# A change to a kernel

A Trainium2 kernel in raw Bass. Each change is traced through the code before it is run; then its result is given, and at the end why.

## The inputs

From the reference program:

~~~python
D_MODEL = 1024
BATCH = 1
SEQ = 512
DEPTH = 2
DEC_BATCH = 8
DEC_SEQ = 4
PAST_LEN = 4096
PAGE_SIZE = 128
N_EVEN = (DEPTH + 1) // 2
N_ODD = DEPTH // 2
D_A = D_MODEL // 2
CONV_W = 31
D_B = D_MODEL // 2
POOL_WINDOWS = (2, 4, 8, 16)
N_POOL_GROUPS = len(POOL_WINDOWS)
POOL_G = D_B // N_POOL_GROUPS
MAX_WIN = max(POOL_WINDOWS)
D_C = D_MODEL
H_C = 8
DH_C = D_C // H_C
CHUNK = 128
D_FF = 4 * D_MODEL
N_MOD = 6
EPS = 1e-6
kernel_name = "hybrid_conv_pool_gmlp_decoder_step"
_drawn_inputs = setup_inputs
def setup_inputs(seed: int = 0) -> dict:
    key = jax.random.key(seed)
    ks = iter(jax.random.split(key, 40))
    f32 = jnp.float32
    nrm = lambda shape, s: jax.random.normal(next(ks), shape, f32) * s
    gain = lambda shape: 1.0 + nrm(shape, 0.1)
    return {
        "x_prompt": nrm((BATCH, SEQ, D_MODEL), 1.0),
        "x_sample": nrm((DEC_BATCH, DEC_SEQ, D_MODEL), 1.0),
        "c_prompt": nrm((BATCH, D_MODEL), 1.0),
        "c_sample": nrm((DEC_BATCH, D_MODEL), 1.0),
        "state_conv": nrm((N_EVEN, DEC_BATCH, CONV_W - 1, D_A), 0.5),
        "state_pool": nrm((N_EVEN, DEC_BATCH, MAX_WIN - 1, D_B), 1.0),
        "w_ada": nrm((DEPTH, D_MODEL, N_MOD * D_MODEL), 0.5 * D_MODEL ** -0.5),
        "b_ada": nrm((DEPTH, N_MOD * D_MODEL), 0.1),
        "g_mix": gain((DEPTH, D_MODEL)),
        "g_ffn": gain((DEPTH, D_MODEL)),
        "w_in_ab": nrm((N_EVEN, D_MODEL, 2 * D_A + D_B), D_MODEL ** -0.5),
        "w_dw": nrm((N_EVEN, CONV_W, D_A), CONV_W ** -0.5),
        "b_dw": nrm((N_EVEN, D_A), 0.02),
        "g_conv_ln": gain((N_EVEN, D_A)),
        "b_conv_ln": nrm((N_EVEN, D_A), 0.02),
        "w_pool": nrm((N_EVEN, N_POOL_GROUPS, POOL_G, POOL_G), POOL_G ** -0.5),
        "s_pool": gain((N_EVEN, D_B)),
        "w_out_ab": nrm((N_EVEN, D_A + D_B, D_MODEL), (D_A + D_B) ** -0.5),
        "w_in_c": nrm((N_ODD, D_MODEL, 2 * D_C), D_MODEL ** -0.5),
        "g_v_ln": gain((N_ODD, D_C)),
        "b_v_ln": nrm((N_ODD, D_C), 0.02),
        "w_spatial": nrm((N_ODD, H_C, CHUNK, CHUNK), CHUNK ** -0.5),
        "b_spatial": gain((N_ODD, H_C, CHUNK)),
        "w_out_c": nrm((N_ODD, D_C, D_MODEL), D_C ** -0.5),
        "w_ffn1": nrm((DEPTH, D_MODEL, D_FF), D_MODEL ** -0.5),
        "w_ffn2": nrm((DEPTH, D_FF, D_MODEL), D_FF ** -0.5),
        "g_final": gain((D_MODEL,)),
    }
def setup_inputs(seed=0):
    import zlib
    import numpy as np
    out = dict(_drawn_inputs(seed))
    spreads = {}
    factors = {'b_dw': 8.0, 'g_conv_ln': 3.177, 'b_conv_ln': 23.103, 'b_v_ln': 2.96, 's_pool': 2.822}
    for name, (base, spread) in spreads.items():
        noise = np.random.default_rng([zlib.crc32(name.encode()), seed]).standard_normal(out[name].shape)
        drawn = base * np.exp(spread * noise) if base else spread * noise
        out[name] = __import__('jax').numpy.asarray(drawn.astype(out[name].dtype))
    for name, factor in factors.items():
        out[name] = (out[name] * factor).astype(out[name].dtype)
    return out
~~~

## The kernel

This version passes the check below. Parts that the changes do not touch are left out, as marked.

~~~python
from contextlib import ExitStack
import concourse.bass as bass
from concourse import mybir
ALU = mybir.AluOpType
ACT = mybir.ActivationFunctionType
F32 = mybir.dt.float32
F32R = mybir.dt.float32r
AX_X = mybir.AxisListType.X
P = 128
D = 1024
KT = D // P
SEQ, BATCH_S, SEQ_S = 512, 8, 4
HP, HB = SEQ // 2, BATCH_S // 2
HS = HB * SEQ_S
HALF = HP + HS
TOK = 2 * HALF
NS = BATCH_S * SEQ_S
DA = D // 2
AT = DA // P
TAPS = 31
# ... lines 21 to 23 left out
FF = 4 * D
QUARTERS = FF // D
HEADS = 8
CHUNK = 128
CHUNKS = SEQ // CHUNK
# ... lines 29 to 31 left out
BN = 256
RAW = 4
PAIRS = 4
PE_TAPS = 22
CONV_STEPS = (AT - 1) * (TAPS + 1) + TAPS - PE_TAPS + 2
IN_AB = (("value", 0), ("gate", 0), ("value", 2), ("gate", 2), ("pool", 0), ("pool", 2))
# ... lines 38 to 40 left out
DIAGS = 8
OUT_BLOCKS = D // BN
FFN_BLOCKS = 2 * OUT_BLOCKS
# ... lines 44 to 50 stand in the diff
    def step(self, instruction):
        instruction.then_inc(self.sem, 1)
        self.n += 1
# ... lines 54 to 56 left out
def plan():
# ... lines 58 to 60 left out
    def tiles(*names):
        for n in names:
            assert n not in tile
            tile[n] = len(tile_list)
            tile_list.append(n)
    tile_list = []
    def load(name, is_block):
        nonlocal blocks, chunks
        item[name] = len(order)
        if is_block:
            block[name] = blocks
            blocks += 1
            order.append(("block", blocks))
        elif name[3] < CPM - 1:
            chunks += 1
            order.append(("ada", chunks))
        else:
            order.append(("tile", tile[name[:3]]))
    def load_ada(layer, i):
        for c in range(CPM):
            load(("ada", layer, i, c), False)
    tiles("vec", "cT")
    tiles(*[("x", k) for k in range(KT)])
    tiles(("ada", 0, SH1), ("stat", 0))
    tiles(*[("conv_hist", j) for j in range(AT)], "pool_hist", ("ada", 0, SC1))
    for b, (kind, m) in enumerate(IN_AB):
# ... lines 87 to 94 stand in the diff
            tiles(("stat", 1))
# ... lines 96 to 106 stand in the diff
    load(("in_ab", 0), True)
    load_ada(0, SC1)
    load(("in_ab", 1), True)
    for b in range(2, MIX_BLOCKS_IN):
        load(("in_ab", b), True)
        if b - 1 in MOD_AFTER:
            load_ada(0, MOD_AFTER[b - 1])
# ... lines 114 to 122 stand in the diff
                load(("ffn", layer, q, j), True)
# ... lines 124 to 135 stand in the diff
                load(("out_c", b), True)
    last = {("in_ab", b): tile[(kind, m + 1)] for b, (kind, m) in enumerate(IN_AB)}
    for b in range(OUT_BLOCKS):
        last[("in_v", b)] = tile[("v_sample", b)]
# ... lines 140 to 143 left out
def hybrid_decoder_step(nc, I, O):
    tile_of, item_of, block_of, last_tile_of, order = plan()
    ctx = ExitStack()
    with ctx:
        def sb(name, shape, dt=F32, where=ctx):
            return where.enter_context(nc.sbuf_tensor(name, shape, dt))
# ... lines 150 to 152 left out
        act_hi = sb("act_hi", [P, KT, 2, HALF], F32R)
        act_lo = sb("act_lo", [P, KT, 2, HALF], F32R)
        in_s_hi = sb("in_s_hi", [P, KT, NS], F32R)
        in_s_lo = sb("in_s_lo", [P, KT, NS], F32R)
        w_hi = sb("w_hi", [P, 2, KT, BN], F32R)
        w_lo = sb("w_lo", [P, 2, KT, BN], F32R)
# ... lines 159 to 183 left out
        g_mix_v = vec[:, 0:2 * KT].rearrange("p (l k) -> p l k", l=2)
# ... lines 185 to 211 left out
        with ExitStack() as zone:
            f_hi = sb("f_hi", [P, KT, 2, HALF], F32R, where=zone)
            f_lo = sb("f_lo", [P, KT, 2, HALF], F32R, where=zone)
# ... lines 215 to 258 left out
        psum_free = [sem(f"psum_free{i}") for i in range(PAIRS)]
# ... lines 260 to 269 left out
        piece_ready, piece_hi, piece_lo = sem("piece_ready"), sem("piece_hi"), sem("piece_lo")
# ... lines 271 to 280 left out
        NORM_UNITS = 2 * KT
# ... lines 282 to 284 left out
        U_FFN0 = U_FFN_IN0 + NORM_UNITS
        U_ODD_IN = U_FFN0 + QUARTERS * KT
# ... lines 287 to 291 left out
        ADDS = LAST + len(HALF_ADDS)
        G_EVEN = 0
        G_FFN0 = ADDS
        G_ODD = G_FFN0 + (QUARTERS - 1) * KT + ADDS
# ... lines 296 to 301 left out
        def _(sp):
# ... lines 303 to 309 left out
            def load(name, src, shape):
                i = item_of[name]
                buffer_free(i)
                dst = raw[:, i % RAW, :].rearrange(shape[0], **shape[1])
                sp.dma_start(dst, src).then_inc(raw_full[i % RAW], 16)
            def load_block(name, w, rows, cols):
                load(name, w[rows:rows + D, cols:cols + BN].rearrange("(k p) n -> p k n", p=P),
                     ("p (k n) -> p k n", {"k": KT}))
            def load_ada(layer, i):
                for c in range(CPM):
                    load(("ada", layer, i, c),
                         I["w_ada"][layer, 2 * P * c:2 * P * (c + 1), i * D:(i + 1) * D].rearrange("(k p) n -> p k n", p=P),
                         ("p (k n) -> p k n", {"k": 2}))
            def load_ffn(layer, modulation):
                w1, w2 = I["w_ffn1"][layer], I["w_ffn2"][layer]
                first = item_of[("ffn", layer, 0, 1)] - 1
# ... lines 326 to 330 left out
                full(sp, tile_of[("ada", 1, modulation)])
# ... lines 332 to 344 left out
            sp.dma_start(c_rows[0:1, :], I["c_prompt"]).then_inc(c_loaded, 16)
            sp.dma_start(c_rows[1:NCOND, :], I["c_sample"]).then_inc(c_loaded, 16)
            sp.dma_start(x_rows[:, :, :], I["x_prompt"][0].rearrange("(c p) d -> p c d", p=P)).then_inc(x_loaded, 16)
            sp.dma_start(xs_rows[:, :, :], I["x_sample"].rearrange("(h b) t d -> (b t) h d", h=2)).then_inc(x_loaded, 16)
# ... lines 349 to 362 left out
            sp.dma_start(O["new_conv_sample"][0, :, 0:keep, :], I["state_conv"][0, :, SEQ_S:HIST, :]).then_inc(out_stored, 16)
            keep_p = PHIST - SEQ_S
            sp.dma_start(O["new_pool_sample"][0, :, 0:keep_p, :], I["state_pool"][0, :, SEQ_S:PHIST, :]).then_inc(out_stored, 16)
# ... lines 366 to 374 stand in the diff
            sp.dma_start(O["new_conv_sample"][0, :, keep:HIST, :], conv_state_rows[:, 1, :]).then_inc(out_stored, 16)
# ... lines 376 to 392 stand in the diff
                load_block(("out_c", b), I["w_out_c"][0], 0, b * BN)
            sp.wait_ge(v_ready, CHUNKS + 1)
            sp.dma_start(O["new_v_sample"][0].rearrange("b t d -> (b t) d"), v_s[:, :]).then_inc(out_stored, 16)
            load_ffn(1, GT2)
# ... lines 397 to 403 left out
            sp.wait_ge(rows_stored, 16 * (CHUNKS + 1))
        @block.gpsimd
        def _(pool):
# ... lines 407 to 418 left out
            for i, w in enumerate(WINDOWS):
                full = own.step(g.memset(inv_count[:, i, :], 1.0 / w))
                own.after(full)
                for t in range(w - 1):
                    last = own.step(g.memset(inv_count[:, i, t:t + 1], 1.0 / (t + 1)))
# ... lines 424 to 448 left out
            def convolve_samples(j):
# ... lines 450 to 455 left out
                have, half = TAPS, 16
                while half:
# ... lines 458 to 460 left out
                    have, half = half, half // 2
# ... lines 462 to 515 left out
            freed(pool, tile_of["ws"])
# ... lines 517 to 520 left out
        def _(pe):
# ... lines 522 to 527 left out
            def product(out, left, right, start, stop):
                for n, (a, b) in enumerate(((0, 0), (0, 1), (1, 0))):
                    mm = nc.tensor.matmul(out, left[a], right[b], start=start and n == 0, stop=stop and n == 2,
                                          skip_group_check=True)
                return mm
            def block_product(b, t, hi, lo, units, k_order=range(KT), first=True, last=True, half=None, norm=None,
                              per_b=None, per_t=None, per_u=None):
# ... lines 535 to 560 left out
            def named_block(name, t_name, hi, lo, units, k_order=range(KT), first=True, last=True, half=None, norm=None):
                block_product(block_of[name], tile_of[t_name], hi, lo, units, k_order, first, last, half, norm)
# ... lines 563 to 565 left out
            def stat_of_half(nth, h):
                t = tile_of[("stat", nth)]
                out = take(t)
                pe.wait_ge(ss_added, sums_before(nth) + ADDS - 2 * (1 - h))
                mm = nc.tensor.matmul(out[:, h, 0:HALF], ones_d[:, :], ss[:, h, :], start=True, stop=True)
                mm.then_inc(psum_full[t % PAIRS] if h else stat_half, 1)
            def ada(layer, i):
                t = tile_of[("ada", layer, i)]
                out = take(t)
                for c in range(CPM):
                    it = item_of[("ada", layer, i, c)]
                    pe.wait_ge(raw_full[it % RAW], 16 * (it // RAW + 1))
                    chunk = raw[:, it % RAW, :].rearrange("p (k j g f) -> p k g j f", k=2, g=4, f=32)
                    for kk in range(2):
                        k = 2 * c + kk
                        for grp in range(4):
                            mm = nc.tensor.matmul(out[32 * grp:32 * grp + 32, 0, 0:2 * P], cT[:, k, :], chunk[:, kk, grp],
                                                  start=(k == 0), stop=(k == KT - 1), skip_group_check=True)
                    if c < CPM - 1:
                        mm.then_inc(ada_used, 1)
                give(t, mm)
            def stat(t, ones, count):
# ... lines 588 to 591 left out
                give(t, mm)
            def quarter(layer, q, units_in, units, norm=None, per=None):
                b0, t0 = block_of[("ffn", layer, q, 0)], tile_of[("ffn", layer, q, 0)]
                per_b = None if per is None else per * FFN_BLOCKS
                per_t = None if per is None else per * (2 * FFN_BLOCKS // PAIRS)
                for half in range(2):
                    for j in range(2):
                        block_product(b0 + j, t0 + 2 * j, act_hi, act_lo, None if j else units_in, half=half, per_b=per_b,
                                      per_t=per_t)
                for j in range(2, OUT_BLOCKS):
                    block_product(b0 + j, t0 + 2 * j, act_hi, act_lo, None, per_b=per_b, per_t=per_t)
                for j in range(OUT_BLOCKS, FFN_BLOCKS):
                    for half in range(2) if norm and j == FFN_BLOCKS - 1 else (None,):
                        block_product(b0 + j, t0 + 2 * j, f_hi, f_lo, None if j > OUT_BLOCKS else units, half=half,
                                      norm=norm if half is not None else None, per_b=per_b, per_t=per_t,
                                      per_u=None if per is None else per * KT)
            def ffn(layer, units_in, units, norm):
                with pe.Fori(0, QUARTERS - 1) as q:
                    quarter(layer, 0, units_in, units, per=q)
                quarter(layer, QUARTERS - 1, units_in, units + (QUARTERS - 1) * KT, norm=norm)
# ... lines 612 to 635 left out
            stat(tile_of[("stat", 0)], ones_d, KT)
# ... lines 637 to 649 left out
            for half in range(2):
                for b in range(2):
                    named_block(("in_ab", b), IN_AB[b], act_hi, act_lo, None if b else U_MIX_IN, half=half)
            for b, name in enumerate(IN_AB):
                if b >= 2:
# ... lines 655 to 660 stand in the diff
            for tap in range(PE_TAPS):
                pe.wait_ge(diag_ready, tap + 1)
                for h in range(2):
# ... lines 664 to 666 left out
                mm.then_inc(diag_used if tap < PE_TAPS - 1 else psum_full[tile_of["conv_pe"] % PAIRS], 1)
            pe.wait_ge(pool_w_loaded, 16)
            for i in range(AT):
                out = take(tile_of[("pool_mix", i)])
# ... lines 671 to 673 left out
                give(tile_of[("pool_mix", i)], mm)
            out = take(tile_of["conv_state"])
# ... lines 676 to 679 left out
            give(tile_of["conv_state"], mm)
            out = take(tile_of["pool_state"])
# ... lines 682 to 684 left out
            give(tile_of["pool_state"], mm)
            out = take(tile_of["conv_mean"])
            pe.wait_ge(conv_s_ready, AT)
            for n, j in enumerate((*range(1, AT), 0)):
                pe.wait_ge(conv_step, j * (TAPS + 1) if j else CONV_STEPS)
                for h in range(2):
# ... lines 691 to 697 stand in the diff
                for h in range(2):
                    mm = nc.tensor.matmul(out[:, h, 0:HALF], ones_a[:, :], channel_squares[:, j, h, :], start=(j == 0),
                                          stop=(j == AT - 1), skip_group_check=True)
            give(tile_of["conv_var"], mm)
# ... lines 702 to 704 left out
            for b in range(2):
                named_block(("out_ab", b), ("out_ab", 2 * b), act_hi, act_lo, None if b else U_MIX_OUT + AT, convolved,
                            first=False)
            ada(1, MOD_IN_OUT[1])
            for b in range(2, OUT_BLOCKS):
                if b < OUT_BLOCKS - 1:
# ... lines 711 to 728 stand in the diff
                if chunks[-1] == CHUNKS - 1:
                    give(t, mm)
            def v_samples(b):
                blk, t = block_of[("in_v", b)], tile_of[("v_sample", b)]
                out = take(t)
                pe.wait_ge(in_s_ready, 2)
                for k in range(KT):
# ... lines 736 to 757 stand in the diff
            give(tile_of["rep"], mm)
            pe.wait_ge(v_ready, CHUNKS + 1)
            freed(pe, tile_of["rep"])
            for h in range(HEADS):
                out = take(tile_of[("spatial", h)])
# ... lines 763 to 769 left out
                give(tile_of[("spatial", h)], mm)
            for b in range(OUT_BLOCKS):
                if b < OUT_BLOCKS - 1:
# ... lines 773 to 779 stand in the diff
            for c in range(CHUNKS):
                pe.wait_ge(y_ready, KT * (1 + c // 2))
                out = take(tile_of[("y", c)])
# ... lines 783 to 794 left out
        def _(act):
            own = Own(act, act_step)
            squares = [0]
            def weights_hi(b, i, t_used=None, per_b=None, per_i=None, per_t=None):
                def at(n, per):
                    return n if per is None else per + n
                act.wait_ge(raw_full[i % RAW], at(16 * (i // RAW + 1), per_i))
                if per_b is not None:
                    full(act, t_used, per_t)
                elif b >= 2:
                    full(act, last_tile_of[b - 2])
                nc.scalar.activation(w_hi[:, b % 2, :, :].rearrange("p k n -> p (k n)"), raw[:, i % RAW, :],
                                     ACT.Copy).then_inc(w_hi_ready, 1)
            def named_hi(name):
                weights_hi(block_of[name], item_of[name])
# ... lines 810 to 830 left out
            def norm_pieces_hi(layer, sh, unit, nth, second, adds=None):
                act.wait_ge(scale_ready, nth + 1)
                for i in range(NORM_UNITS + 1):
                    h, k = divmod(i, KT)
                    n = unit + i
                    if adds is not None and i == SQUARES_AT:
                        square_halves(adds, 1)
                    if adds is not None and i == ROOT_AT:
                        root_of_half(nth, 1)
                    if i == SECOND_AT:
                        named_hi(second)
                    if i < NORM_UNITS:
                        act.wait_ge(xr_ready, nth * NORM_UNITS + i + 1)
                        if n >= 4:
                            act.wait_ge(piece_lo, max(n - 3, unit))
                        own.step(nc.scalar.activation(half_slot(piece, n)[:, 0:HP], half_slot(work, i)[:, 0:HP], ACT.Identity,
                                                      bias=mod[:, layer, sh, k, 0:1], scale=scale[:, k, 0:1]))
                    if i:
                        own.after(own.n - 1 if i < NORM_UNITS else own.n)
                        act.wait_ge(piece_ready, n)
                        h, k = divmod(i - 1, KT)
                        nc.scalar.activation(act_hi[:, k, h], half_slot(piece, n - 1), ACT.Copy).then_inc(piece_hi, 1)
# ... lines 853 to 856 left out
                t = tile_of[("stat", nth)]
# ... lines 858 to 862 left out
            def relu(t, n, per_t=None, per_u=None):
                full(act, t, per_t)
                act.wait_ge(piece_ready, n - 1 if per_u is None else per_u + (n - 1))
                nc.scalar.activation(work[:, n % 2], pair(t)[:, :, 0:HALF], ACT.Relu).then_inc(psum_free[t % PAIRS], 1)
            def quarter(layer, q, units, adds=None, per=None, last=False, following=None):
                b0, i0, t0 = (block_of[("ffn", layer, q, 0)], item_of[("ffn", layer, q, 1)] - 1, tile_of[("ffn", layer, q, 0)])
                per_b = None if per is None else per * FFN_BLOCKS
                per_i = None if per is None else per * (16 * FFN_BLOCKS // RAW)
# ... lines 871 to 876 stand in the diff
                    if j < OUT_BLOCKS:
                        for m in range(2 * j, 2 * j + 2):
                            relu(t0 + m, units + m, per_t, per_u)
                            if m:
# ... lines 881 to 890 stand in the diff
                done = (QUARTERS - 1) * KT
                quarter(layer, QUARTERS - 1, units + done, adds + done, last=True, following=following)
                square_halves(adds + done, 0)
# ... lines 894 to 899 left out
            act.dma_start(vec_rows[0:16, 0, :], I["g_mix"].rearrange("l (k p) -> (l k) p", p=P)).then_inc(vec_loaded, 16)
            act.dma_start(vec_rows[16:32, 0, :], I["g_ffn"].rearrange("l (k p) -> (l k) p", p=P)).then_inc(vec_loaded, 16)
            act.dma_start(vec_rows[32:40, 0, :], I["g_final"].rearrange("(k p) -> k p", p=P)).then_inc(vec_loaded, 16)
            for i, name in enumerate(("b_dw", "g_conv_ln", "b_conv_ln", "s_pool")):
                act.dma_start(vec_rows[40 + 4 * i:44 + 4 * i, 0, :],
                              I[name][0].rearrange("(k p) -> k p", p=P)).then_inc(vec_loaded, 16)
            act.dma_start(vec_rows[0:NB_ADA, 1, :], I["b_ada"].rearrange("l (k p) -> (l k) p", p=P)).then_inc(vec_loaded, 16)
            act.dma_start(vec_rows[0:NTAP, 2, :], I["w_dw"][0].rearrange("t (j p) -> (t j) p", p=P)).then_inc(vec_loaded, 16)
            act.dma_start(w_pool_sb[:, :, :], I["w_pool"][0].rearrange("g i o -> i g o")).then_inc(pool_w_loaded, 16)
# ... lines 909 to 931 left out
            root(tile_of[("stat", 0)])
# ... lines 933 to 944 left out
            for b in range(MIX_BLOCKS_IN):
                if b:
                    named_hi(("in_ab", b + 1) if b + 1 < MIX_BLOCKS_IN else ("out_ab", 0))
                kind, first = IN_AB[b]
# ... lines 949 to 973 left out
            t = tile_of["conv_pe"]
# ... lines 975 to 977 left out
                t, n = tile_of[("pool_mix", g)], U_MIX_OUT + g
# ... lines 979 to 994 left out
                    freed(act, tile_of["conv_mean"])
                nc.scalar.activation(flat(channel_squares[:, j]), flat(acc[:, j]), ACT.Square).then_inc(channel_sq, 1)
            root(tile_of["conv_var"])
# ... lines 998 to 1014 left out
                            square_x(m, adds + m)
                square_halves(adds, 0)
# ... lines 1017 to 1033 stand in the diff
                        full(act, t)
                        nc.scalar.activation(u[:, m], pair(t)[:, :, 0:HALF], ACT.Copy).then_inc(psum_free[t % PAIRS], 1)
                else:
                    if b == 0:
                        t = tile_of["ws"]
                        full(act, t)
                        nc.scalar.activation(ws_t.rearrange("p (a h) t -> p a (h t)", a=2), pair(t), ACT.Copy)\
                          .then_inc(psum_free[t % PAIRS], 1)
                    t = tile_of[("v", b)]
                    full(act, t)
                    nc.scalar.activation(v[:, :, b * BN:(b + 1) * BN].rearrange("p (a c) n -> p a c n", a=2),
                                         pair(t).rearrange("p a (c n) -> p a c n", n=BN), ACT.Copy).then_inc(psum_free[t % PAIRS], 1)
                    t = tile_of[("v_sample", b)]
# ... lines 1047 to 1053 stand in the diff
                    rows, src = (NS, v_s[:, :]) if c == CHUNKS else (P, v[:, c, :])
                    nc.scalar.activation((sq, work)[c % 2][0:rows].rearrange("p i h t -> p (i h t)")[:, 0:D], src,
                                         ACT.Square).then_inc(v_sq, 1)
                    act.wait_ge(v_var, c + 1)
                    nc.scalar.activation(lnst[0:rows, c, 2:3], lnst[0:rows, c, 1:2], ACT.Sqrt, bias=eps[0:rows, 0:1],
                                         scale=1.0 / D).then_inc(v_root, 1)
# ... lines 1060 to 1085 left out
        def _(dve):
# ... lines 1087 to 1090 left out
            def weights_lo(b, i, per_b=None):
                dve.wait_ge(w_hi_ready, b + 1 if per_b is None else per_b + (b + 1))
                dv.tensor_tensor(w_lo[:, b % 2, :, :].rearrange("p k n -> p (k n)"), raw[:, i % RAW, :],
                                 w_hi[:, b % 2, :, :].rearrange("p k n -> p (k n)").bitcast(F32), ALU.subtract)\
                  .then_inc(w_lo_ready, 1)
            def named_lo(name):
                weights_lo(block_of[name], item_of[name])
# ... lines 1098 to 1100 left out
            def piece_to_lo(dst_lo, dst_hi, n, per=None):
                dve.wait_ge(piece_hi, n + 1 if per is None else per + (n + 1))
                dv.tensor_tensor(flat(dst_lo), flat(piece[:, n % 2]), flat(dst_hi).bitcast(F32), ALU.subtract)\
                  .then_inc(piece_lo, 1)
# ... lines 1105 to 1130 left out
                    dv.tensor_copy(lnst[:, 0, 3:4], eps[:, :]).then_inc(psum_free[tile_of[("stat", nth)] % PAIRS], 1)
# ... lines 1132 to 1135 left out
            def modulation(layer, i):
                t = tile_of[("ada", layer, i)]
                full(dve, t)
                own.after(own.n)
                dv.transpose(mod_t.rearrange("p k c -> p (k c)"), pair(t)[:, 0, 0:2 * P]).then_inc(psum_free[t % PAIRS], 1)
                freed(dve, t)
                own.step(dv.tensor_tensor(mod[:, layer, i], mod_t[:, :, 0:NCOND],
                                          b_ada_v[:, layer, i, :].unsqueeze(2).broadcast_to([P, KT, NCOND]), ALU.add))
            def norm_pieces(layer, sc, gains, unit, nth, second, adds_halves=None, filler=None):
# ... lines 1145 to 1172 left out
            def gated_add(a, m, t, layer, gate, per_a=None, per_t=None):
# ... lines 1174 to 1186 left out
                dv.tensor_tensor(tmp, sample(pair(t)), per_seq(gates), ALU.mult).then_inc(psum_free[t % PAIRS], 1)
                freed(dve, t, per_t)
                dv.tensor_tensor(sample(x[:, m]), sample(x[:, m]), tmp, ALU.add).then_inc(x_sample_done, 1)
            def gated_add_halves(a0, t0, layer, gate, number):
                def step(h):
                    for i in range(2 * h, 2 * h + 2):
# ... lines 1193 to 1199 left out
                        dve.wait_ge(x_sample_done, a)
                        dv.scalar_tensor_tensor(x[:, m, h, 0:HP], pair(t)[:, h, 0:HP], gates[:, 0:1], x[:, m, h, 0:HP],
                                                ALU.mult, ALU.add).then_inc(x_prompt_done, 1)
                        tmp = gated_s[:, a % 2, 0:HS].rearrange("p (b t) -> p b t", t=SEQ_S)
                        mult = dv.tensor_tensor(tmp, sample_half(pair(t), h), per_seq_half(gates, h), ALU.mult)
                        if h:
                            dve_freed = mult.then_inc(psum_free[t % PAIRS], 1)
                            freed(dve, t)
                        else:
                            own.after(own.step(mult))
                        dv.tensor_tensor(sample_half(x[:, m], h), sample_half(x[:, m], h), tmp, ALU.add)\
                          .then_inc(x_sample_done, 1)
                return step
            def quarter(layer, units, a0, q=0, per=None, last=False, following=None):
                b0, i0, t0 = (block_of[("ffn", layer, q, 0)], item_of[("ffn", layer, q, 1)] - 1, tile_of[("ffn", layer, q, 0)])
                per_b = None if per is None else per * FFN_BLOCKS
# ... lines 1216 to 1221 stand in the diff
                            piece_free(n, per_u)
                            freed(dve, t0 + m, per_t)
                            dv.tensor_tensor(flat(piece[:, n % 2]), flat(work[:, n % 2]), flat(work[:, n % 2]), ALU.mult)\
                              .then_inc(piece_ready, 1)
                            if m:
                                piece_to_lo(f_lo[:, m - 1], f_hi[:, m - 1], n - 1, per_u)
                        else:
                            if m == KT:
                                piece_to_lo(f_lo[:, KT - 1], f_hi[:, KT - 1], units + KT - 1, per_u)
                            if last and m >= KT + LAST:
                                continue
# ... lines 1233 to 1240 stand in the diff
                with dve.Fori(0, QUARTERS - 1) as q:
                    quarter(layer, units, a0, per=q)
                done = (QUARTERS - 1) * KT
                quarter(layer, units + done, a0 + done, q=QUARTERS - 1, last=True, following=following)
                step = gated_add_halves(a0 + done + LAST, tile_of[("ffn", layer, QUARTERS - 1, KT + LAST)], layer, GT2, number)
                step(0)
                sum_squares_of_half(0)
                if following:
                    named_lo(following)
                return step
# ... lines 1251 to 1277 left out
            inverse_root(tile_of[("stat", 0)], 1)
# ... lines 1279 to 1284 left out
            def convolve(count):
                for _ in range(count):
# ... lines 1287 to 1296 left out
                        freed(dve, tile_of["conv_pe"])
# ... lines 1298 to 1306 left out
                    if nth == 0:
                        dv.tensor_scalar(dst, src, w, b_dw_v[:, j:j + 1], ALU.mult, ALU.add).then_inc(conv_step, 1)
                    elif nth == 1:
                        dv.tensor_scalar(dst, src, w, None, ALU.mult).then_inc(conv_step, 1)
                    else:
                        dv.scalar_tensor_tensor(dst, src, w, dst, ALU.mult, ALU.add).then_inc(conv_step, 1)
            for b in range(MIX_BLOCKS_IN):
                if b:
                    named_lo(("in_ab", b + 1) if b + 1 < MIX_BLOCKS_IN else ("out_ab", 0))
                kind, first = IN_AB[b]
                for m in range(first, first + 2) if kind == "gate" else ():
# ... lines 1318 to 1320 left out
                    dv.tensor_tensor(a_ext[:, m, HIST:HIST + SEQ].rearrange("p (h t) -> p h t", h=2), prompt(pair(t_a)),
                                     prompt(work[:, m % 2]), ALU.mult).then_inc(a_ready, 1)
                    dve.wait_ge(a_ready, m + 1)
                    dv.tensor_tensor(a_ext_s[:, m, :, HIST:HIST + SEQ_S].rearrange("p (h b) t -> p h b t", h=2),
                                     sample(pair(t_a)), sample(work[:, m % 2]), ALU.mult).then_inc(psum_free[t_a % PAIRS], 1)
                    freed(dve, t_a)
                if b >= 1:
# ... lines 1328 to 1333 stand in the diff
                piece_to_lo(act_lo[:, AT + g], act_hi[:, AT + g], U_MIX_OUT + g)
                convolve(2)
            dve.wait_ge(conv_step, CONV_STEPS)
            t = tile_of["conv_mean"]
            full(dve, t)
# ... lines 1339 to 1345 stand in the diff
            for j in range(AT + 2):
                if j < AT:
                    if j >= 2:
                        dve.wait_ge(silu_ready, j - 1)
                    dv.tensor_tensor(flat(work[:, j % 2]), flat(acc[:, j]), flat(rstd), ALU.mult).then_inc(norm_ready, 1)
                if 0 < j <= AT:
# ... lines 1352 to 1355 left out
                    dv.tensor_tensor(flat(piece[:, n % 2]), flat(acc[:, j - 1]), flat(sq[:, (j - 1) % 2]), ALU.mult)\
                      .then_inc(piece_ready, 1)
                if j > 1:
                    piece_to_lo(act_lo[:, j - 2], act_hi[:, j - 2], U_MIX_OUT + AT + j - 2)
# ... lines 1360 to 1368 stand in the diff
                own.step(dv.reduce_sum(lnst[0:rows, c, 0:1], src, AX_X))
                own.after(own.n)
                own.step(dv.tensor_scalar(lnst[0:rows, c, 0:1], lnst[0:rows, c, 0:1], 1.0 / D, None, ALU.mult))
                own.after(own.n)
                dv.tensor_scalar(src, src, lnst[0:rows, c, 0:1], None, ALU.subtract).then_inc(v_centred, 1)
# ... lines 1374 to 1377 left out
                dv.tensor_copy(lnst[0:rows, c, 3:4], lnst[0:rows, c, 1:2]).then_inc(v_var, 1)
                dve.wait_ge(v_root, c + 1)
                own.step(dv.reciprocal(lnst[0:rows, c, 2:3], lnst[0:rows, c, 2:3]))
                own.after(own.n)
                own.step(dv.scalar_tensor_tensor(src, src, lnst[0:rows, c, 2:3], g_v[0:rows, :], ALU.mult, ALU.mult))
# ... lines 1383 to 1398 stand in the diff
                mm = dv.tensor_tensor(
                    ws_seq[:, h],
                    pair(t)[0:NS, 0, h * SEQ_S:(h + 1) * SEQ_S].unsqueeze(1).broadcast_to([NS, BATCH_S, SEQ_S]),
# ... lines 1402 to 1404 left out
                else:
                    mm.then_inc(psum_free[t % PAIRS], 1)
# ... lines 1407 to 1409 left out
                t = tile_of[("spatial", h)]
# ... lines 1411 to 1428 left out
            halves = project("out_c", G_ODD, 1, 2, ("ffn", 1, 0, 0))
            inverse_root_of_half(3, 0)
            norm_pieces(1, SC2, g_ffn_v[:, 1, :], U_FFN_IN1, 3, ("ffn", 1, 0, 1), halves, lambda: modulation(1, GT2))
            halves = ffn(1, U_FFN1, G_FFN1, 3)
# ... lines 1433 to 1465 left out
~~~

## The check

Each version is built for the chip and then run in the instruction-level simulator with its race detector on. The run must end, and the outputs must be finite and agree with the reference within bounds. A version can fail by a data race, a semaphore race, a deadlock, NaN or inf, wrong values, a read of memory that it has not written, or a refusal by the build. The simulator fills memory that was never written with NaN and refuses most reads of bytes that still belong to an earlier tile.

## Change 1, to the kernel above

~~~diff
--- before.py
+++ after.py
@@ -44,7 +44,10 @@
 CPM = 4
 SH1, SC1, GT1, SH2, SC2, GT2 = range(NMOD)
 MOD_AFTER = {1: GT1, 3: SH2, 4: SC2}
-MOD_IN_OUT = {1: SH1, 2: SC1, 3: GT1}
+MOD_IN_OUT = {1: SC1, 3: GT1}
+IN_C = (*(("in_v", b) for b in range(4)), *(("in_u", b) for b in range(4)))
+MOD_IN_C = {5: SH2, 7: SC2}
+MOD_OUT_C = {3: GT2}
 class Own:
     def __init__(self, eng, sem):
         self.eng, self.sem, self.n = eng, sem, 0
@@ -87,8 +90,8 @@
         tiles((kind, m), (kind, m + 1))
         if b in MOD_AFTER:
             tiles(("ada", 0, MOD_AFTER[b]))
-    tiles("conv_pe", *[("pool_mix", g) for g in range(AT)], "conv_state", "pool_state")
-    tiles("conv_mean", ("ada", 0, GT2), "conv_var")
+    tiles(("ada", 0, GT2), "conv_pe", *[("pool_mix", g) for g in range(AT)], "conv_state", "pool_state")
+    tiles("conv_mean", ("ada", 1, SH1), "conv_var")
     for b in range(OUT_BLOCKS):
         tiles(("out_ab", 2 * b), ("out_ab", 2 * b + 1))
         if b == OUT_BLOCKS - 1:
@@ -96,11 +99,19 @@
         if b in MOD_IN_OUT:
             tiles(("ada", 1, MOD_IN_OUT[b]))
     tiles(*[("ffn", 0, q, m) for q in range(QUARTERS) for m in range(2 * KT)])
-    tiles(("stat", 2), ("ada", 1, SH2), ("u", 0), ("u", 1), ("v", 0), "ws", ("v_sample", 0))
-    for b in range(1, OUT_BLOCKS):
-        tiles(("v", b), ("v_sample", b))
-    tiles(*[("u", m) for m in range(2, KT)], ("ada", 1, SC2), "rep", *[("spatial", h) for h in range(HEADS)])
-    tiles(*[("out_c", m) for m in range(KT)], ("stat", 3), ("ada", 1, GT2))
+    tiles(("stat", 2), ("v", 0), "ws", ("v", 1), ("v_sample", 0), ("v_sample", 1))
+    for n, (name, b) in enumerate(IN_C):
+        if n >= 2:
+            tiles(*((("v", b), ("v_sample", b)) if name == "in_v" else (("u", 2 * b), ("u", 2 * b + 1))))
+        if n in MOD_IN_C:
+            tiles(("ada", 1, MOD_IN_C[n]))
+    tiles("rep", *[("spatial", h) for h in range(HEADS)])
+    for b in range(OUT_BLOCKS):
+        tiles(("out_c", 2 * b), ("out_c", 2 * b + 1))
+        if b == OUT_BLOCKS - 1:
+            tiles(("stat", 3))
+        if b in MOD_OUT_C:
+            tiles(("ada", 1, MOD_OUT_C[b]))
     tiles(*[("ffn", 1, q, m) for q in range(QUARTERS) for m in range(2 * KT)])
     tiles(("stat", 4), *[("y", c) for c in range(CHUNKS)], ("y_sample", 0), ("y_sample", 1))
     load_ada(0, SH1)
@@ -114,9 +125,10 @@
     load(("out_ab", 0), True)
     load(("out_ab", 1), True)
     load_ada(0, GT2)
-    for b in range(2, OUT_BLOCKS):
-        load(("out_ab", b), True)
-        load_ada(1, MOD_IN_OUT[b - 1])
+    load_ada(1, SH1)
+    load(("out_ab", 2), True)
+    load_ada(1, SC1)
+    load(("out_ab", 3), True)
     for layer, gate in ((0, GT1), (1, GT2)):
         for q in range(QUARTERS):
             for j in range(FFN_BLOCKS):
@@ -124,12 +136,10 @@
                 if q == 0 and j == 0:
                     load_ada(1, gate)
         if layer == 0:
-            load(("in_u", 0), True)
-            load_ada(1, SH2)
-            for b in range(OUT_BLOCKS):
-                load(("in_v", b), True)
-            for b in range(1, OUT_BLOCKS):
-                load(("in_u", b), True)
+            for n, name in enumerate(IN_C):
+                load(name, True)
+                if n - 1 in MOD_IN_C:
+                    load_ada(1, MOD_IN_C[n - 1])
             load(("out_c", 0), True)
             load_ada(1, SC2)
             for b in range(1, OUT_BLOCKS):
@@ -366,9 +376,10 @@
             for b in range(2):
                 load_block(("out_ab", b), I["w_out_ab"][0], 0, b * BN)
             load_ada(0, GT2)
-            for b in range(2, OUT_BLOCKS):
-                load_block(("out_ab", b), I["w_out_ab"][0], 0, b * BN)
-                load_ada(1, MOD_IN_OUT[b - 1])
+            load_ada(1, SH1)
+            load_block(("out_ab", 2), I["w_out_ab"][0], 0, 2 * BN)
+            load_ada(1, SC1)
+            load_block(("out_ab", 3), I["w_out_ab"][0], 0, 3 * BN)
             freed(sp, tile_of["conv_state"])
             freed(sp, tile_of["pool_state"])
             sp.dma_start(O["new_conv_prompt"][0, 0], conv_state_rows[NS - HIST:NS, 0, :]).then_inc(out_stored, 16)
@@ -376,17 +387,18 @@
             sp.dma_start(O["new_pool_prompt"][0, 0], pool_state_rows[NS - PHIST:NS, 0, :]).then_inc(out_stored, 16)
             sp.dma_start(O["new_pool_sample"][0, :, keep_p:PHIST, :], pool_state_rows[:, 1, :]).then_inc(out_stored, 16)
             load_ffn(0, GT1)
-            load_block(("in_u", 0), I["w_in_c"][0], 0, 0)
-            load_ada(1, SH2)
+            for b in range(2):
+                load_block(("in_v", b), I["w_in_c"][0], 0, D + b * BN)
             sp.wait_ge(x_sample_done, G_ODD)
             sp.dma_start(ws_rows, I["w_spatial"][0].rearrange("h t s -> t h s")).then_inc(odd_loaded, 16)
             sp.dma_start(b_s[:, :, :], I["b_spatial"][0].partition_broadcast(P)).then_inc(odd_loaded, 16)
             sp.dma_start(g_v[:, :], I["g_v_ln"][0].partition_broadcast(P)).then_inc(odd_loaded, 16)
             sp.dma_start(b_v[:, :], I["b_v_ln"][0].partition_broadcast(P)).then_inc(odd_loaded, 16)
-            for b in range(OUT_BLOCKS):
-                load_block(("in_v", b), I["w_in_c"][0], 0, D + b * BN)
-            for b in range(1, OUT_BLOCKS):
-                load_block(("in_u", b), I["w_in_c"][0], 0, b * BN)
+            for n, (name, b) in enumerate(IN_C):
+                if n >= 2:
+                    load_block((name, b), I["w_in_c"][0], 0, (D if name == "in_v" else 0) + b * BN)
+                if n - 1 in MOD_IN_C:
+                    load_ada(1, MOD_IN_C[n - 1])
             load_block(("out_c", 0), I["w_out_c"][0], 0, 0)
             load_ada(1, SC2)
             for b in range(1, OUT_BLOCKS):
@@ -655,6 +667,7 @@
                     named_block(("in_ab", b), name, act_hi, act_lo, None)
                 if b in MOD_AFTER:
                     ada(0, MOD_AFTER[b])
+            ada(0, GT2)
             conv = take(tile_of["conv_pe"])
             pe.wait_ge(a_ready, 1)
             freed(pe, tile_of[("value", 0)])
@@ -691,7 +704,7 @@
                     mm = nc.tensor.matmul(out[:, h, 0:HALF], ones_a[:, :], acc[:, j, h, :], start=(n == 0), stop=(n == AT - 1),
                                           skip_group_check=True)
             give(tile_of["conv_mean"], mm)
-            ada(0, GT2)
+            ada(1, SH1)
             out = take(tile_of["conv_var"])
             for j in range(AT):
                 pe.wait_ge(channel_sq, j + 1)
@@ -711,18 +724,21 @@
                     named_block(("out_ab", b), ("out_ab", 2 * b), act_hi, act_lo, None)
                 else:
                     block_before_norm(("out_ab", b), ("out_ab", 2 * b), 1)
-                ada(1, MOD_IN_OUT[b])
+                if b in MOD_IN_OUT:
+                    ada(1, MOD_IN_OUT[b])
             stat_of_half(1, 1)
             ffn(0, U_FFN_IN0, U_FFN0, 2)
-            ada(1, SH2)
-            stat_of_half(2, 1)
-            def v_chunks(b, chunks):
+            def v_chunks(b, chunks, split=None, norm=None):
                 blk, t = block_of[("in_v", b)], tile_of[("v", b)]
                 pe.wait_ge(w_lo_ready, blk + 1)
                 out = take(t) if chunks[0] == 0 else pair(t)
                 for c in chunks:
                     rows = slice((c % 2) * CHUNK, (c % 2 + 1) * CHUNK)
+                    if norm and c == chunks[-1]:
+                        stat_of_half(norm, 1)
                     for k in range(KT):
+                        if split is not None and c == chunks[0]:
+                            pe.wait_ge(piece_lo, split + k + 1)
                         mm = product(out[:, c // 2, (c % 2) * BN:(c % 2 + 1) * BN],
                                      (act_hi[:, k, c // 2, rows], act_lo[:, k, c // 2, rows]),
                                      (w_hi[:, blk % 2, k, :], w_lo[:, blk % 2, k, :]), k == 0, k == KT - 1)
@@ -736,22 +752,27 @@
                     mm = product(out[0:NS, 0, 0:BN], (in_s_hi[:, k, :], in_s_lo[:, k, :]),
                                  (w_hi[:, blk % 2, k, :], w_lo[:, blk % 2, k, :]), k == 0, k == KT - 1)
                 give(t, mm)
-            named_block(("in_u", 0), ("u", 0), act_hi, act_lo, U_ODD_IN, half=0)
-            v_chunks(0, range(0, 2))
-            named_block(("in_u", 0), ("u", 0), act_hi, act_lo, U_ODD_IN, half=1)
+            v_chunks(0, range(0, 2), split=U_ODD_IN, norm=2)
+            v_chunks(1, range(0, 2))
             pe.wait_ge(odd_loaded, 64)
             out = take(tile_of["ws"])
             for h in range(HEADS):
                 mm = nc.tensor.transpose(out[:, h // 4, (h % 4) * P:(h % 4 + 1) * P], ws_rows[:, h, :], ident[:, :])
             give(tile_of["ws"], mm)
-            v_chunks(0, range(2, 4))
+            v_chunks(0, range(2, 4), split=U_ODD_IN + KT)
+            v_chunks(1, range(2, 4))
             v_samples(0)
-            for b in range(1, OUT_BLOCKS):
-                v_chunks(b, range(CHUNKS))
-                v_samples(b)
-            for b in range(1, OUT_BLOCKS):
-                named_block(("in_u", b), ("u", 2 * b), act_hi, act_lo, None)
-            ada(1, SC2)
+            v_samples(1)
+            for n, (name, b) in enumerate(IN_C):
+                if n < 2:
+                    continue
+                if name == "in_v":
+                    v_chunks(b, range(CHUNKS))
+                    v_samples(b)
+                else:
+                    named_block(("in_u", b), ("u", 2 * b), act_hi, act_lo, None)
+                if n in MOD_IN_C:
+                    ada(1, MOD_IN_C[n])
             out = take(tile_of["rep"])
             pe.wait_ge(ws_masked, 1)
             mm = nc.tensor.matmul(out[0:NS, 0, 0:HEADS * SEQ_S], replicate[:, :, :], ws_t[:, :, 0:SEQ_S], start=True, stop=True)
@@ -773,7 +794,8 @@
                     named_block(("out_c", b), ("out_c", 2 * b), act_hi, act_lo, None if b else U_ODD_OUT)
                 else:
                     block_before_norm(("out_c", b), ("out_c", 2 * b), 3)
-            ada(1, GT2)
+                if b in MOD_OUT_C:
+                    ada(1, MOD_OUT_C[b])
             stat_of_half(3, 1)
             ffn(1, U_FFN_IN1, U_FFN1, 4)
             stat_of_half(4, 1)
@@ -871,6 +893,10 @@
                 per_t = None if per is None else per * (2 * FFN_BLOCKS // PAIRS)
                 per_u = None if per is None else per * KT
                 for j in range(FFN_BLOCKS):
+                    if j < FFN_BLOCKS - 2 or not last:
+                        weights_hi(b0 + j + 2, i0 + j + 2, t0 + 2 * j + 1, per_b, per_i, per_t)
+                    elif following and j == FFN_BLOCKS - 2:
+                        named_hi(following)
                     if last and j > OUT_BLOCKS:
                         for m in range(2 * (j - 1) - KT, 2 * j - KT):
                             square_x(m, adds + m)
@@ -881,10 +907,6 @@
                                 piece_to_hi(f_hi[:, m - 1], units + m - 1, per_u)
                     elif j == OUT_BLOCKS:
                         piece_to_hi(f_hi[:, KT - 1], units + KT - 1, per_u)
-                    if j < FFN_BLOCKS - 2 or not last:
-                        weights_hi(b0 + j + 2, i0 + j + 2, t0 + 2 * j + 1, per_b, per_i, per_t)
-                    elif following and j == FFN_BLOCKS - 2:
-                        named_hi(following)
             def ffn(layer, units, adds, following=None):
                 with act.Fori(0, QUARTERS - 1) as q:
                     quarter(layer, 0, units, per=q)
@@ -1017,17 +1039,16 @@
             project("out_ab", G_EVEN, ("ffn", 0, 0, 0), split=2)
             root_of_half(1, 0)
             norm_pieces_hi(0, SH2, U_FFN_IN0, 1, ("ffn", 0, 0, 1), G_EVEN)
-            ffn(0, U_FFN0, G_FFN0, ("in_u", 0))
+            ffn(0, U_FFN0, G_FFN0, ("in_v", 0))
             root_of_half(2, 0)
-            norm_pieces_hi(1, SH1, U_ODD_IN, 2, ("in_v", 0), G_FFN0 + (QUARTERS - 1) * KT)
-            sequence = [("in_u", 0), *[("in_v", b) for b in range(OUT_BLOCKS)], *[("in_u", b) for b in range(1, OUT_BLOCKS)]]
+            norm_pieces_hi(1, SH1, U_ODD_IN, 2, ("in_v", 1), G_FFN0 + (QUARTERS - 1) * KT)
             act.wait_ge(piece_lo, U_ODD_IN + NORM_UNITS)
             for dst, src in ((in_s_hi, act_hi), (in_s_lo, act_lo)):
                 nc.scalar.activation(dst.rearrange("p k (h t) -> p k h t", h=2), src[:, :, :, HP:HALF].bitcast(F32),
                                      ACT.Copy).then_inc(in_s_ready, 1)
-            for n, (name, b) in enumerate(sequence):
+            for n, (name, b) in enumerate(IN_C):
                 if n:
-                    named_hi(sequence[n + 1] if n + 1 < len(sequence) else ("out_c", 0))
+                    named_hi(IN_C[n + 1] if n + 1 < len(IN_C) else ("out_c", 0))
                 if name == "in_u":
                     for m in (2 * b, 2 * b + 1):
                         t = tile_of[("u", m)]
@@ -1047,7 +1068,8 @@
                     full(act, t)
                     nc.scalar.activation(v_s[:, b * BN:(b + 1) * BN], pair(t)[0:NS, 0, 0:BN], ACT.Copy)\
                       .then_inc(psum_free[t % PAIRS], 1)
-                for c in {4: (0,), 5: (1, 2), 6: (3, 4)}.get(n, ()):
+                if n >= OUT_BLOCKS - 1:
+                    c = n - (OUT_BLOCKS - 1)
                     act.wait_ge(v_centred, c + 1)
                     if c >= 2:
                         act.wait_ge(v_var, c - 1)
@@ -1216,6 +1238,8 @@
                 per_t = None if per is None else per * (2 * FFN_BLOCKS // PAIRS)
                 per_u = None if per is None else per * KT
                 for j in range(FFN_BLOCKS):
+                    if j < FFN_BLOCKS - 2 or not last:
+                        weights_lo(b0 + j + 2, i0 + j + 2, per_b)
                     for m in range(2 * j, 2 * j + 2):
                         if j < OUT_BLOCKS:
                             n = units + m
@@ -1233,8 +1257,6 @@
                             gated_add(a0 + m - KT, m - KT, t0 + m, layer, GT2, per_u, per_t)
                             if last and m > KT:
                                 sum_square(m == KT + 1)
-                    if j < FFN_BLOCKS - 2 or not last:
-                        weights_lo(b0 + j + 2, i0 + j + 2, per_b)
                 if last:
                     sum_square(False)
             def ffn(layer, units, a0, number, following=None):
@@ -1328,6 +1350,7 @@
                     convolve(15)
                 if b in MOD_AFTER:
                     modulation(0, MOD_AFTER[b])
+            modulation(0, GT2)
             named_lo(("out_ab", 1))
             convolve(len(conv_ops) - at_op[0] - 2 * AT)
             for g in range(AT):
@@ -1339,7 +1362,7 @@
             for j in range(AT):
                 dv.tensor_tensor(acc[:, j], acc[:, j], pair(t)[:, :, 0:HALF], ALU.subtract)\
                   .then_inc(centred if j < AT - 1 else psum_free[t % PAIRS], 1)
-            modulation(0, GT2)
+            modulation(1, SH1)
             inverse_root(tile_of["conv_var"], 2)
             dve.wait_ge(centred, AT - 1)
             freed(dve, t)
@@ -1360,9 +1383,9 @@
             halves = project("out_ab", G_EVEN, 0, 0, ("ffn", 0, 0, 0), split=2)
             inverse_root_of_half(1, 0)
             norm_pieces(0, SC2, g_ffn_v[:, 0, :], U_FFN_IN0, 1, ("ffn", 0, 0, 1), halves, lambda: modulation(1, GT1))
-            halves = ffn(0, U_FFN0, G_FFN0, 1, ("in_u", 0))
+            halves = ffn(0, U_FFN0, G_FFN0, 1, ("in_v", 0))
             inverse_root_of_half(2, 0)
-            norm_pieces(1, SC1, g_mix_v[:, 1, :], U_ODD_IN, 2, ("in_v", 0), halves, lambda: modulation(1, SH2))
+            norm_pieces(1, SC1, g_mix_v[:, 1, :], U_ODD_IN, 2, ("in_v", 1), halves)
             def v_norm(c):
                 rows, src = (NS, v_s[:, :]) if c == CHUNKS else (P, v[:, c, :])
                 own.after(own.n)
@@ -1383,16 +1406,17 @@
                 own.after(own.n)
                 dv.tensor_tensor(src, src, b_v[0:rows, :], ALU.add).then_inc(v_ready, 1)
             dve.wait_ge(odd_loaded, 64)
-            sequence = [("in_u", 0), *[("in_v", b) for b in range(OUT_BLOCKS)], *[("in_u", b) for b in range(1, OUT_BLOCKS)]]
-            for n, (name, b) in enumerate(sequence):
+            for n in range(len(IN_C)):
                 if n:
-                    named_lo(sequence[n + 1] if n + 1 < len(sequence) else ("out_c", 0))
-                if n == 4:
+                    named_lo(IN_C[n + 1] if n + 1 < len(IN_C) else ("out_c", 0))
+                if n == OUT_BLOCKS - 1:
                     freed(dve, tile_of[("v", OUT_BLOCKS - 1)])
                     freed(dve, tile_of[("v_sample", OUT_BLOCKS - 1)])
-                for c in {4: (0,), 5: (1, 2), 6: (3, 4)}.get(n, ()):
+                if n >= OUT_BLOCKS - 1:
+                    c = n - (OUT_BLOCKS - 1)
                     v_norm(c)
-            modulation(1, SC2)
+                if n in MOD_IN_C:
+                    modulation(1, MOD_IN_C[n])
             t = tile_of["rep"]
             full(dve, t)
             for h in range(HEADS):
~~~

### Trace

1. Hunks in order.
- Constants: `MOD_IN_OUT` loses a key; `IN_C`, `MOD_IN_C`, `MOD_OUT_C` are new.
- `plan()` tiles: ("ada",0,GT2) goes before "conv_pe", ("ada",1,SH1) takes its old place, and the odd-layer tiles are reordered (PSUM slot t % 4).
- `plan()` loads: SH1 directly after GT2, then out_ab 2, SC1, out_ab 3; odd layer by `IN_C` (raw slots i % 4).
- SP: the same load changes.
- PE: `ada(0, GT2)` before conv_pe; `ada(1, SH1)` after conv_mean; `v_chunks` gains `split` and `norm`; in_v 0 and 1 are interleaved; later ada calls follow the dictionaries.
- ACT: in `quarter`, `weights_hi` moves to the head of trip j; odd layer by `IN_C`; v_norm steps one per n.
- DVE: `weights_lo` moves to the head of trip j; `modulation(0, GT2)` before `named_lo(("out_ab", 1))`; `modulation(1, SH1)` after conv_mean; odd layer by `IN_C`.

2. Do plan and SP agree on the load order? In both, the even layer is out_ab 0, out_ab 1, four GT2 chunks, four SH1 chunks, out_ab 2, four SC1 chunks, out_ab 3. In the odd layer, both load in_v 0..3, in_u 0, in_u 1, in_u 2 (n=6, with n-1=5 loading SH2), in_u 3, out_c 0, SC2. At n=7, n-1=6 adds nothing. The `load_ffn` calls still place GT1 and GT2 after ffn block 0. The orders agree.

3. Do PE tiles follow the plan? The plan gives GT2, conv_pe, pool_mix, states, conv_mean, SH1, conv_var. PE calls `ada(0, GT2)`, `take(conv_pe)`, ..., conv_mean, `ada(1, SH1)`, conv_var. In out_ab, block 1 is followed by SC1 (`MOD_IN_OUT[1]`), and block 3 by stat 1 and GT1, as before. PE takes the odd layer as v0, stat 2 (inside `v_chunks`, if chunk 1 is where half 1 is finished), v1, ws, v_sample 0, 1. `stat_of_half(2, 1)` uses `take`, or a continuation, in an order that depends on the left-out definition of `take`; the plan's (stat 2, v 0) matches if half 0 of stat 2 was taken at the end of `ffn`, whose norm argument is 2. That part stands in left-out lines.

4. Can the moved `modulation(0, GT2)` finish? Name the raw items: out_ab 0 = A, out_ab 1 = A+1, GT2 chunks c0..c3 = A+2..A+5. `RAW = 4`, and `dst = raw[:, i % RAW, :]`. So c2 (A+4) reuses the slot of A, and c3 (A+5) reuses the slot of A+1, out_ab 1. SP issues `buffer_free(i)` before each DMA. The body is left out, but its table stores ("block", blocks) for a weight block. Out_ab 1 is block 7, so its record is ("block", 8). The last reader of that raw slot is `weights_lo`: `dv.tensor_tensor(w_lo..., raw[:, i % RAW, :], ...)`, which increments `w_lo_ready`.

5. When does DVE read raw for out_ab 1? In the loop, b=1 does in_ab 2, b=2 in_ab 3, b=3 in_ab 4, b=4 in_ab 5, and b=5 does `("out_ab", 0)`. With in_ab 0 and 1 done earlier, `w_lo_ready` stands at 7. Next on the DVE queue is `modulation(0, GT2)`, and only after it `named_lo(("out_ab", 1))`, which would bring 8.

6. What does the modulation wait for? `full(dve, t)` for ("ada",0,GT2). PE gives that tile only after `for c in range(CPM)`, and for c=3 it waits `pe.wait_ge(raw_full[it % RAW], 16 * (it // RAW + 1))` for item A+5. SP cannot issue A+5 until out_ab 1 is converted. The cycle is: DVE waits for the PE tile, PE waits for the c3 DMA, SP waits for out_ab 1's low half, and that stands behind the waiting DVE instruction in DVE's stream. The Trainium skill's PSUM page describes the VectorE queue as strict FIFO, so the later subtract cannot pass.

7. Does another route break the cycle? Could c3 be free earlier because the slot count is off? One chunk is k=2 by 1024 = 2048 floats and one block is KT*BN = 2048 floats, so each is one slot. An in-loop case checks the count: for b=1, in_ab 2 = X and the GT1 chunks are X+1..X+4; c3 reuses X, and DVE does `named_lo(in_ab 2)` before `modulation(0, GT1)`. It closes there because the conversion comes first. The old GT2 modulation came after `named_lo(out_ab 1)` and closed too. Here the order is inverted. If `buffer_free` failed to wait for the low conversion, c3 would overwrite unread data, but the block record in `order` exists for that wait.

8. The moved weights in `quarter`. For trip j=4, ACT now begins with `weights_hi(b0 + 6, i0 + 6, t0 + 9, ...)`. With `per_b` set it does `full(act, t_used, per_t)` with t_used = t0+9, the second tile of block j=4. That block is `block_product(b0 + j, ..., f_hi, f_lo, ... units)`, whose contraction covers k=0..7, including f_hi[7].

9. Who writes f_hi[7]? `elif j == OUT_BLOCKS: piece_to_hi(f_hi[:, KT - 1], ...)`, on ACT in the same trip, now after the `weights_hi`. In trips j<4 only m-1, up to 6, is written. So ACT waits for a product that needs the piece standing behind it. PE's wait on units is in left-out lines, but the operand `units` is passed for exactly this block. The old order wrote f_hi[7] first. DVE has the same shape: `weights_lo(b0+6)` waits for `w_hi_ready` ahead of `piece_to_lo(f_lo[:, KT - 1])`. In trips 0..3 the product reads only act_hi/act_lo, so the early wait is met. This is a second cycle, in the first `Fori` trip, later in the program than step 6.

10. Remaining places, briefly. DVE's `modulation(1, SH1)` follows the conv_mean subtraction, when out_ab 1's low half would be done; the SH1 chunks A+6..A+9 reuse the GT2 slots, which `ada_used` and the tile free. SC1's chunks follow out_ab 2 (A+10) and take A+11..A+14, so c3 needs A+10 converted; DVE's order there lies in `project`, left out. For SH2, at n=5 DVE does `named_lo(IN_C[6])` before `modulation`, and the c3 slot is in_u 2, so it closes. At n=7 out_c 0 is converted before SC2, which closes. `v_norm` at n=3..7 gives c=0..4, the same on ACT and DVE.

11. Weighing. The step 4 to 6 cycle is met first and holds on every schedule, since it comes from fixed queue orders and the slot arithmetic A+5 - 4 = A+1. The step 8 to 9 cycle would stop the kernel later anyway. Neither yields a wrong value or a race before the stop. The forecast is a deadlock.

Verdict before the run: it deadlocks (chance of passing: 3 in 100).

### Result

The version deadlocked.

~~~text
DeadlockException: Deadlock detected!
simulate(): machine quiescent with 49 timeline(s) still parked — deadlock:
  core 0 I-119: parked on SemWait { wait: SyncWait { sync_type: semaphore, id: 113, ant_name: Some("w_lo_ready"), wait_mode: sem_ge_imm, wait_value: Some(8), wait_reg: None }, receive_overhead_ns: 0 }
  core 0 I-1868: parked on SemWait { wait: SyncWait { sync_type: semaphore, id: 111, ant_name: Some("raw_full3"), wait_mode: sem_ge_imm, wait_value: Some(128), wait_reg: None }, receive_overhead_ns: 29 }
  core 0 I-704: parked on SemWait { wait: SyncWait { sync_type: semaphore, id: 153, ant_name: Some("scale_ready"), wait_mode: sem_ge_imm, wait_value: Some(2), wait_reg: None }, receive_overhead_ns: 8 }
  core 0 I-7712: parked on SemWait { wait: SyncWait { sync_type: semaphore, id: 151, ant_name: Some("diag_used"), wait_mode: sem_ge_imm, wait_value: Some(1), wait_reg: None }, receive_overhead_ns: 8 }
[cut]
~~~

## Why change 1 failed

Another version passed the same check. Against the failing version (the hunks that bear on the fault; 4 others are left out):

~~~diff
--- before.py
+++ after.py
@@ -44,7 +44,7 @@
 CPM = 4
 SH1, SC1, GT1, SH2, SC2, GT2 = range(NMOD)
 MOD_AFTER = {1: GT1, 3: SH2, 4: SC2}
-MOD_IN_OUT = {1: SC1, 3: GT1}
+MOD_IN_OUT = {1: SH1, 2: SC1, 3: GT1}
 IN_C = (*(("in_v", b) for b in range(4)), *(("in_u", b) for b in range(4)))
 MOD_IN_C = {5: SH2, 7: SC2}
 MOD_OUT_C = {3: GT2}
@@ -90,8 +90,8 @@
         tiles((kind, m), (kind, m + 1))
         if b in MOD_AFTER:
             tiles(("ada", 0, MOD_AFTER[b]))
-    tiles(("ada", 0, GT2), "conv_pe", *[("pool_mix", g) for g in range(AT)], "conv_state", "pool_state")
-    tiles("conv_mean", ("ada", 1, SH1), "conv_var")
+    tiles("conv_pe", *[("pool_mix", g) for g in range(AT)], "conv_state", "pool_state")
+    tiles("conv_mean", ("ada", 0, GT2), "conv_var")
     for b in range(OUT_BLOCKS):
         tiles(("out_ab", 2 * b), ("out_ab", 2 * b + 1))
         if b == OUT_BLOCKS - 1:
@@ -125,10 +125,9 @@
     load(("out_ab", 0), True)
     load(("out_ab", 1), True)
     load_ada(0, GT2)
-    load_ada(1, SH1)
-    load(("out_ab", 2), True)
-    load_ada(1, SC1)
-    load(("out_ab", 3), True)
+    for b in range(2, OUT_BLOCKS):
+        load(("out_ab", b), True)
+        load_ada(1, MOD_IN_OUT[b - 1])
     for layer, gate in ((0, GT1), (1, GT2)):
         for q in range(QUARTERS):
             for j in range(FFN_BLOCKS):
@@ -376,10 +375,9 @@
             for b in range(2):
                 load_block(("out_ab", b), I["w_out_ab"][0], 0, b * BN)
             load_ada(0, GT2)
-            load_ada(1, SH1)
-            load_block(("out_ab", 2), I["w_out_ab"][0], 0, 2 * BN)
-            load_ada(1, SC1)
-            load_block(("out_ab", 3), I["w_out_ab"][0], 0, 3 * BN)
+            for b in range(2, OUT_BLOCKS):
+                load_block(("out_ab", b), I["w_out_ab"][0], 0, b * BN)
+                load_ada(1, MOD_IN_OUT[b - 1])
             freed(sp, tile_of["conv_state"])
             freed(sp, tile_of["pool_state"])
             sp.dma_start(O["new_conv_prompt"][0, 0], conv_state_rows[NS - HIST:NS, 0, :]).then_inc(out_stored, 16)
@@ -667,7 +663,6 @@
                     named_block(("in_ab", b), name, act_hi, act_lo, None)
                 if b in MOD_AFTER:
                     ada(0, MOD_AFTER[b])
-            ada(0, GT2)
             conv = take(tile_of["conv_pe"])
             pe.wait_ge(a_ready, 1)
             freed(pe, tile_of[("value", 0)])
@@ -704,7 +699,7 @@
                     mm = nc.tensor.matmul(out[:, h, 0:HALF], ones_a[:, :], acc[:, j, h, :], start=(n == 0), stop=(n == AT - 1),
                                           skip_group_check=True)
             give(tile_of["conv_mean"], mm)
-            ada(1, SH1)
+            ada(0, GT2)
             out = take(tile_of["conv_var"])
             for j in range(AT):
                 pe.wait_ge(channel_sq, j + 1)
@@ -897,15 +892,15 @@
                         weights_hi(b0 + j + 2, i0 + j + 2, t0 + 2 * j + 1, per_b, per_i, per_t)
                     elif following and j == FFN_BLOCKS - 2:
                         named_hi(following)
-                    if last and j > OUT_BLOCKS:
-                        for m in range(2 * (j - 1) - KT, 2 * j - KT):
+                    if last and OUT_BLOCKS <= j < FFN_BLOCKS - 1:
+                        for m in range(2 * j - KT, 2 * j + 2 - KT):
                             square_x(m, adds + m)
                     if j < OUT_BLOCKS:
                         for m in range(2 * j, 2 * j + 2):
                             relu(t0 + m, units + m, per_t, per_u)
                             if m:
                                 piece_to_hi(f_hi[:, m - 1], units + m - 1, per_u)
-                    elif j == OUT_BLOCKS:
+                    if j == OUT_BLOCKS - 1:
                         piece_to_hi(f_hi[:, KT - 1], units + KT - 1, per_u)
             def ffn(layer, units, adds, following=None):
                 with act.Fori(0, QUARTERS - 1) as q:
@@ -1249,9 +1244,9 @@
                               .then_inc(piece_ready, 1)
                             if m:
                                 piece_to_lo(f_lo[:, m - 1], f_hi[:, m - 1], n - 1, per_u)
+                            if m == KT - 1:
+                                piece_to_lo(f_lo[:, m], f_hi[:, m], n, per_u)
                         else:
-                            if m == KT:
-                                piece_to_lo(f_lo[:, KT - 1], f_hi[:, KT - 1], units + KT - 1, per_u)
                             if last and m >= KT + LAST:
                                 continue
                             gated_add(a0 + m - KT, m - KT, t0 + m, layer, GT2, per_u, per_t)
@@ -1350,7 +1345,6 @@
                     convolve(15)
                 if b in MOD_AFTER:
                     modulation(0, MOD_AFTER[b])
-            modulation(0, GT2)
             named_lo(("out_ab", 1))
             convolve(len(conv_ops) - at_op[0] - 2 * AT)
             for g in range(AT):
@@ -1362,7 +1356,7 @@
             for j in range(AT):
                 dv.tensor_tensor(acc[:, j], acc[:, j], pair(t)[:, :, 0:HALF], ALU.subtract)\
                   .then_inc(centred if j < AT - 1 else psum_free[t % PAIRS], 1)
-            modulation(1, SH1)
+            modulation(0, GT2)
             inverse_root(tile_of["conv_var"], 2)
             dve.wait_ge(centred, AT - 1)
             freed(dve, t)
~~~

`modulation(0, GT2)` was put on DVE ahead of `named_lo(("out_ab", 1))`. Counting `plan()` loads from 0, out_ab 1 is item 27 and the GT2 chunks are items 28 to 31. With `RAW = 4`, item 31 takes slot 3, which out_ab 1 holds. PE's wait for it is `16 * (31 // 4 + 1)` = 128 on `raw_full3`, as printed for I-1868. Six in_ab blocks plus out_ab 0 make 7, so out_ab 1 is the eighth block (index 7, recorded as 8). I-119's wait for `w_lo_ready` 8 is then likely SP's `buffer_free` for item 31; its body is left out. The eighth increment comes from `named_lo(("out_ab", 1))`, behind `full(dve, t)` in `modulation`. DVE waits for PE, PE for the DMA, SP for DVE. The printed `diag_used` wait for 1 fits PE never reaching conv_pe.

The rule is the ring arithmetic in the code plus in-order VectorE issue, a skill page fact. The repair deletes the early `modulation(0, GT2)` and `ada(0, GT2)`, and puts the tile, the PE call and the modulation back at conv_mean, after out_ab 1 is converted. That cures the cycle. The restored SH1 placement and load order go with it. A chip would hang too, since the same semaphore waits can never be met (not run).

The trace in hindsight. The forecast was right. Steps 4 to 6 decided it: A is item 26, c3 is A+5 = 31, its slot is that of A+1 = 27, and `w_lo_ready` stops at 7. The two printed waits agree. Step 4 rested on the left-out body of `buffer_free`; the wait for 8 supports that reading. Step 3's stat 2 order and step 9's wait on `units` rested on left-out lines, and this message does not reach them. The second fault of steps 8 and 9 was not run. The passing version does not have it: ACT now calls `piece_to_hi(f_hi[:, KT - 1], ...)` at `j == OUT_BLOCKS - 1`, and DVE calls `piece_to_lo` at `m == KT - 1`, both before the weight conversion of trip 4.

To carry over. When a consumer of streamed chunks moves earlier on an in-order engine, take its last chunk's item number minus the ring size. Check that the release of that older item does not stand behind the consumer on the same engine.
